# A change to a kernel

A Trainium2 kernel in raw Bass. Each change is traced through the code before it is run; then its result is given, and at the end why.

## The inputs

From the reference program:

~~~python
D_MODEL = 1024
BATCH = 1
SEQ = 256
DEPTH = 1
ROPE_THETA = 500000.0
EPS = 1e-6
Q_BLOCK = 128
A_HEADS = 8
A_KV_HEADS = 2
A_HEAD_DIM = 64
A_ROT_DIM = A_HEAD_DIM // 4
IDX_HEADS = 8
IDX_DIM = 64
IDX_ROT_DIM = IDX_DIM // 4
INDEX_TOPK_MAX = 256
B_HEADS = 8
B_Q_RANK = 256
B_KV_RANK = 128
B_NOPE_DIM = 64
B_ROPE_DIM = 32
B_V_DIM = 64
D_FF = 2816
CONV_WIDTH = 3
A_Q_W = A_HEADS * A_HEAD_DIM
A_KV_W = A_KV_HEADS * A_HEAD_DIM
IDX_Q_W = IDX_HEADS * IDX_DIM
B_OUT_W = B_HEADS * B_V_DIM
IN_SPLITS = [A_Q_W, A_KV_W, A_KV_W, IDX_Q_W, IDX_DIM, IDX_HEADS,
             B_Q_RANK, B_KV_RANK, B_ROPE_DIM, D_MODEL, D_MODEL]
IN_PROJ_W = int(sum(IN_SPLITS))
IN_OFFSETS = [int(o) for o in np.cumsum(IN_SPLITS)[:-1]]
DEPTH_2 = 2
N_MIXERS = 2
N_A_LAYERS = (DEPTH_2 + 1) // 2
N_B_LAYERS = DEPTH_2 // 2
HGRN_EXPAND = 128
HGRN_HEADS = D_MODEL // HGRN_EXPAND
HGRN_FDIM = HGRN_HEADS * HGRN_EXPAND
HGRN_IDIM = D_MODEL // HGRN_HEADS
HGRN_CHUNK = 64
ATTN_HEADS = 8
def setup_inputs(seed=0):
    out = dict(first_inputs(seed))
    for name, value in second_inputs(seed + 1).items():
        if name != "x":
            out[name + "_2"] = value
    return out
def setup_inputs(seed=0):
    import zlib
    import numpy as np
    out = dict(_drawn_inputs(seed))
    spreads = {}
    factors = {'idx_k_norm_g': 3.418,
     'q_a_norm_g': 8.0,
     'kv_a_norm_g': 8.0,
     'norm_ffn_g': 3.147,
     'conv_b': 5.811,
     'norm_mix_2': 3.91,
     'norm_ffn_2': 3.038,
     'hgrn_lb_logits_2': 6.549,
     'hgrn_out_norm_2': 4.887,
     'final_norm_2': 2.829}
    for name, (base, spread) in spreads.items():
        noise = np.random.default_rng([zlib.crc32(name.encode()), seed]).standard_normal(out[name].shape)
        drawn = base * np.exp(spread * noise) if base else spread * noise
        out[name] = __import__('jax').numpy.asarray(drawn.astype(out[name].dtype))
    for name, factor in factors.items():
        out[name] = (out[name] * factor).astype(out[name].dtype)
    return out
~~~

## The kernel

This version passes the check below. Parts that the changes do not touch are left out, as marked.

~~~python
import math
from contextlib import ExitStack
import concourse.bass as bass
import numpy as np
from concourse import mybir
F32 = mybir.dt.float32
F32R = mybir.dt.float32r
I32 = mybir.dt.int32
ALU = mybir.AluOpType
ACT = mybir.ActivationFunctionType
AX_X = mybir.AxisListType.X
P = 128
S = 256
TT = S // P
D = 1024
DC = D // P
NF = 2816
PAIRS = NF // 256
HEADS = 8
# ... lines 20 to 23 left out
MOBA_SCALE = 128 ** -0.5
EPS = 1e-6
# ... lines 26 to 42 left out
NEAR = 32
# ... lines 44 to 63 left out
def plan_granules():
    g, at = [], {}
    def mark(name):
        at[name] = len(g)
# ... lines 68 to 133 left out
    return g, at
def build(nc, a, out):
    granules, G = plan_granules()
# ... lines 137 to 142 stand in the diff
            return ctx.enter_context(nc.sbuf_tensor(name, shape, dt))
        raw = sb("raw", [P, RING, GW])
        w_hi = sb("w_hi", [P, RING, GW], F32R)
        w_lo = sb("w_lo", [P, RING, GW], F32R)
        x_both = sb("x_both", [P, DC, 2, S], F32R)
        x_hi, x_lo = x_both[:, :, 0, :], x_both[:, :, 1, :]
        hid_hi = sb("hid_hi", [P, 4, S], F32R)
        hid_lo = sb("hid_lo", [P, 4, S], F32R)
# ... lines 151 to 155 left out
        stat = sb("stat", [P, 196])
# ... lines 157 to 159 left out
        ps = ctx.enter_context(nc.psum_tensor("ps", [P, 8, 512], F32))
# ... lines 161 to 197 left out
        scaled = region(6144, TT, D)
        squared = region(8192, TT, D)
# ... lines 200 to 211 left out
        qm_T = region(0, HEADS, S)
        km_T = region(2048, HEADS, S)
# ... lines 214 to 217 left out
        ssq = stat[:, 0:18]
        var = stat[:, 18:36]
        rstd = stat[:, 36:54]
# ... lines 221 to 233 left out
        ssq_half, var_half = stat[:, 160:178], stat[:, 178:196]
# ... lines 235 to 238 left out
        names = """small_in mix_in first_in second_in first_hi first_lo gate_scale first_x taps_in pos_in posrow_in const_in shapes_in gain_in table_in masks_in final_in final2_in bias_out bias_in out_done
# ... lines 240 to 242 left out
            row_ready half_turned half_hi half_lo grow_in last_gate og_part og_scaled f_half f_sum q_half q_sum
            proj_copied gate_copied ssq6_ready var6_ready rstd6_ready c_scaled idx_ready qk_ready kr_ready
            group_done group_copied uq_part dots_done relu_done relu_used qb_copied qb_ready kv_copied v_copied
            scores_done neg_ready exp_done prob_ready probT_done probT_copied pv_done o_copied
            ohi_ready olo_ready
# ... lines 248 to 254 stand in the diff
        block = ctx.enter_context(nc.Block())
        def granule_views(n):
            name, layer, k0, kc, c0, cols = granules[n]
            dst = raw[:, n % RING, 0:kc * cols].rearrange("p (c n) -> p c n", c=kc)
            return dst, cols
        def turned(k, t, half):
            return (0 if k in (1, 4) else 4) + 2 * half + t
        EARLY_BANKS = (4, 6)
        early = ps[:, 4:8:2, :]
        def step(k, t, half):
            return 4 * (k - 1) + 2 * t + half + 1
# ... lines 266 to 272 left out
        def half_row(half):
            return slice(512 * half, 512 * half + 512)
        def f32(ap):
            return ap.bitcast(F32)
# ... lines 277 to 284 left out
        def _(sp):
            def load(n, i=None, step=None):
# ... lines 287 to 291 left out
                if i is None:
                    src = w[k0 * P:(k0 + kc) * P, c0:c0 + cols]
                elif step == "columns":
                    src = w[k0 * P:(k0 + kc) * P, bass.ds(sp.snap(i * 512 + c0), cols)]
                else:
                    src = w[bass.ds(sp.snap(i * 512 + k0 * P), kc * P), c0:c0 + cols]
# ... lines 298 to 341 left out
        def _(pool):
            then = Chain(pool, s["pool_step"])
            def power(src, dst, ready, n, signal):
                w = src.shape[1]
                pool.wait_ge(ready, n)
                pool.tensor_tensor(dst, src, minus_half[:, 0:w], ALU.pow).then_inc(signal, 1)
# ... lines 348 to 388 left out
            pool.wait_ge(s["pv_done"], 16)
            gain(2, a["norm_ffn_g"][0])
            inverse_rms(1)
# ... lines 392 to 406 stand in the diff
                pool.wait_ge(s["ssq_ready"], 6 + 2 * t)
                pool.tensor_tensor(h[:, t, :], scaled[:, t, :], rstd[:, 4 + t:5 + t].broadcast_to((P, D)), ALU.mult).then_inc(s["h_final"], 1)
            pool.memset(near.rearrange("p a b -> p (a b)"), 0.0)
            pool.memset(pairs.rearrange("p a b c -> p (a b c)"), 0.0).then_inc(s["pairs_zero"], 1)
            pool.wait_ge(s["row_ready"], step(3, 1, 1))
# ... lines 412 to 416 left out
            pool.wait_ge(s["row_ready"], step(5, 1, 1))
            gain(6, a["norm_mix_2"][1])
            pool.wait_ge(s["bias_out"], 16)
            for r in range(0, P, COPIES):
                pool.wait_ge(s["products_done"], G["ffn1"] + 3 + 3 * (r // COPIES))
# ... lines 422 to 424 left out
            pool.wait_ge(s["row_ready"], step(6, 1, 1))
# ... lines 426 to 429 left out
        def _(act):
            then = Chain(act, s["act_step"])
            def hi(n, i=None):
                more, turns = (0, 0) if i is None else (6 * i, 32 * i)
                _, _, _, kc, _, cols = granules[n]
                act.wait_ge(raw_in[n % RING], turns + 16 * (n // RING + 1))
                if n >= RING:
                    act.wait_ge(s["products_done"], more + (n - RING + 1))
                act.activation(w_hi[:, n % RING, 0:kc * cols], raw[:, n % RING, 0:kc * cols], ACT.Copy).then_inc(s["hi_ready"], 1)
# ... lines 439 to 441 left out
            def first_operand_hi(c0, c1):
                for c in range(c0, c1):
                    if c % 2 == 0:
                        act.wait_ge(s["xt_done"], c // 2 + 1)
                    act.activation(x_hi[:, c, :], ps[:, c // 2, 256 * (c % 2):256 * (c % 2) + 256], ACT.Copy,
                                   scale=vcol[:, 0, V_MIX1 + c:V_MIX1 + c + 1]).then_inc(s["xhi_ready"], 1)
# ... lines 448 to 451 left out
            def square(m, t, c):
                base, columns = ADDED[m]
                act.wait_ge(s["h_added"], base + ((2 if c == 0 else 3 + t) if columns else 2 * t + c + 1))
                col = 2 * m + t
                acc = (ssq if c else ssq_half)[:, col:col + 1]
                act.activation(xn[:, t, half_row(c)], h[:, t, half_row(c)], ACT.Square, accum_out=acc).then_inc(
                    s["ssq_ready" if c else "half_ready"], 1)
            def units(first, count, psum_scores, copy_o, extra):
                def exps(u):
                    act.wait_ge(s["neg_ready"], u + 1)
                    for j in range(2):
                        src, dst = psum_scores(u, j)
                        ins = act.activation(dst, src, ACT.Exp, scale=-1.0,
                                             bias=neg_max[:, 2 * (u % 2) + j:2 * (u % 2) + j + 1],
                                             accum_out=row_sum[:, 2 * (u % 2) + j:2 * (u % 2) + j + 1])
                    ins.then_inc(s["exp_done"], 1)
                def output(u):
                    act.wait_ge(s["pv_done"], u + 1)
                    copy_o(u)
                def turned_probs(u):
                    act.wait_ge(s["probT_done"], u + 1)
                    n, dst = prob_T_of(u)
                    act.activation(dst, ps[:, u % 2, 0:n], ACT.Copy).then_inc(s["probT_copied"], 1)
                if first == 0:
                    exps(0)
                    exps(1)
                    copy_gate(0, G["gate0"] + 1, 6)
                    for u in range(0, count, 2):
                        extra(u)
                        if u >= 2:
                            output(u - 2)
                        if u + 2 < count:
                            exps(u + 2)
                        if u >= 2:
                            output(u - 1)
                        turned_probs(u)
                        if u + 2 < count:
                            exps(u + 3)
                        turned_probs(u + 1)
                        extra(u + 1)
                    output(count - 2)
                    output(count - 1)
                    return
                for u in range(first, first + count):
                    if u + 1 < first + count:
                        exps(u + 1)
                    if u > first:
                        output(u - 1)
                    turned_probs(u)
                    extra(u)
                output(first + count - 1)
# ... lines 503 to 761 left out
                    post(10, n0 + 28, n0 + 31)
            def hi_next(n, i=None):
                if n < G["end"]:
# ... lines 765 to 786 stand in the diff
            act.dma_start(masks, a["pair_masks"]).then_inc(s["masks_in"], 16)
            for j in range(4):
                act.wait_ge(s["products_done"], nf + j + 1)
                act.activation(K[:, 2 * j:2 * j + 2, :], fq_sums(j)[:, :, S:2 * S], ACT.Copy).then_inc(s["f_half"], 1)
                hi(nf + 3 + j)
                act.wait_ge(s["f_sum"], j + 1)
                act.activation(K[:, 2 * j:2 * j + 2, :], K[:, 2 * j:2 * j + 2, :], ACT.Sigmoid).then_inc(s["f_sig"], 1)
            for j in range(4):
                act.wait_ge(s["products_done"], nf + 5 + j)
                act.activation(Q[:, 2 * j:2 * j + 2, :], fq_sums(4 + j)[:, :, S:2 * S], ACT.Copy).then_inc(s["q_half"], 1)
# ... lines 797 to 801 left out
            def copy_block(b):
                bank = 4 + 2 * (b % 2)
                act.wait_ge(s["products_done"], nf + 8 + 2 * b + 2)
                c = 512 * (b % 2)
                dst = (inp if b < 2 else ogate)[:, :, c:c + 512]
                act.activation(dst, ps[:, bank:bank + 2, :], ACT.Copy if b < 2 else ACT.Sigmoid).then_inc(
                    s["inp_copied"] if b < 2 else s["og_copied"], 1)
            def copy_gate_tile(t):
                act.wait_ge(s["og_part"] if t == 0 else s["products_done"], 1 if t == 0 else nf + 16)
                act.activation(ogate[:, t, 512:D], ps[:, 6 + t, :], ACT.Sigmoid).then_inc(s["og_copied"], 1)
# ... lines 812 to 818 left out
            def copy_corner(level, s0, n):
                act.wait_ge(s["pairs_done"], level + 1)
                src = ps[s0:s0 + n, 2:3, :] if n == NEAR else ps[s0:s0 + n, 0:2, :]
# ... lines 822 to 838 left out
            act.activation(pairs_x, ps[:, 4:6, :].rearrange("p a (b c) -> p (a b) c", c=P), ACT.Copy).then_inc(s["cross_copied"], 1)
            def square_out(t):
                act.wait_ge(s["o_done"], t + 1)
                for c in range(2):
                    acc = (ssq if c else ssq_half)[:, 8 + t:9 + t]
                    act.activation(xn[:, t, half_row(c)], ps[:, t + 2 * c, :], ACT.Square, accum_out=acc).then_inc(
# ... lines 845 to 851 left out
            hi(nh + 10)
            operand_hi(4, 1, 0)
            operand_hi(4, 1, 1)
            hi(nh + 11)
            border(5, 5, G["ffn1"])
# ... lines 857 to 867 stand in the diff
                    act.activation(v_m[:, :, 0:512], ps[:, 0:2, :], ACT.Copy).then_inc(s["mv_copied"], 1)
                    return
                for t in range(TT):
                    act.wait_ge(s["mv_part"] if t == 0 else s["products_done"], 1 if t == 0 else nm + 12)
                    act.activation(v_m[:, t, 512:D], ps[:, 6 + t, :], ACT.Copy).then_inc(s["mv_copied"], 1)
# ... lines 873 to 875 left out
            def first_exps(u):
                act.wait_ge(s["neg_ready"], u + 1)
                for j in range(2):
                    src, dst = scores2(u, j)
                    ins = act.activation(dst, src, ACT.Exp, scale=-1.0, bias=neg_max[:, j:j + 1], accum_out=row_sum[:, j:j + 1])
                ins.then_inc(s["exp_done"], 1)
            def copy_o2(u):
                t, j = (u - 16) % 2, (u - 16) // 2
                dst = (hid_hi if j < 2 else x_hi)[:, 2 * j:2 * j + 2, P * t:P * t + P]
                act.activation(dst,
                               ps[:, 4 + u % 2, 0:256].rearrange("p (a b) -> p a b", a=2), ACT.Copy).then_inc(s["mo_hi"], 1)
# ... lines 887 to 905 stand in the diff
            border(7, 7, G["ffn2"])
            ffn(G["ffn2"], 2)
            def scale_half(t):
                act.wait_ge(s["rstd_ready"], 17 + t)
                act.wait_ge(s["half_scaled"], t + 1)
                act.activation(h[:, t, 0:512], scaled[:, t, 0:512], ACT.Copy, scale=rstd[:, 16 + t:17 + t]).then_inc(s["out_a"], 1)
            for t in range(TT):
                act.wait_ge(s["last_added"], 2 * t + 2)
                act.activation(xn[:, t, 0:512], h[:, t, 0:512], ACT.Square, accum_out=ssq_half[:, t:t + 1]).then_inc(s["half_ready"], 1)
                act.wait_ge(s["last_added"], 2 * t + 3)
                if t == 1:
                    act.activation(xn[:, 1, 512:768], h[:, 1, 512:768], ACT.Square, accum_out=ssq_third).then_inc(s["half_ready"], 1)
                    act.wait_ge(s["last_added"], 6)
                    act.activation(xn[:, 1, 768:D], h[:, 1, 768:D], ACT.Square, accum_out=ssq[:, 17:18]).then_inc(s["ssq_ready"], 1)
                else:
                    act.activation(xn[:, 0, 512:D], h[:, 0, 512:D], ACT.Square, accum_out=ssq[:, 16:17]).then_inc(s["ssq_ready"], 1)
# ... lines 922 to 926 left out
        def _(dve):
            then = Chain(dve, s["dve_step"])
            def lo(n, i=None):
                _, _, _, kc, _, cols = granules[n]
                sl = slice(0, kc * cols)
                dve.wait_ge(s["hi_ready"], (n + 1) if i is None else 6 * i + (n + 1))
                dve.tensor_tensor(w_lo[:, n % RING, sl], raw[:, n % RING, sl], f32(w_hi[:, n % RING, sl]), ALU.subtract).then_inc(s["lo_ready"], 1)
            def lo_of(*ns):
                for n in ns:
                    lo(n)
# ... lines 937 to 945 left out
            def operand_lo(k, t, half, scale=1.0):
                dve.wait_ge(s["half_hi"], step(k, t, half))
                at = (slice(None), slice(4 * half, 4 * half + 4), slice(P * t, P * t + P))
                dve.scalar_tensor_tensor(x_lo[at], ps[:, turned(k, t, half), :].rearrange("p (a b) -> p a b", a=4), scale,
                                         f32(x_hi[at]), ALU.mult, ALU.subtract).then_inc(s["half_lo"], 1)
# ... lines 951 to 953 left out
                dve.tensor_scalar(var[:, c:c + 1], ssq[:, c:c + 1], 1.0 / D, EPS, ALU.mult, ALU.add).then_inc(s["var_ready"], 1)
# ... lines 955 to 969 left out
            def add(t, c, bank):
                hv = h[:, t, half_row(c)]
                return dve.tensor_tensor(hv, ps[:, bank, :], hv, ALU.add).then_inc(s["h_added"], 1)
            def add_columns(n0, bank):
                dve.wait_ge(s["products_done"], n0 + 2)
                dve.tensor_tensor(h[:, :, 0:512], ps[:, bank:bank + 2, :], h[:, :, 0:512], ALU.add).then_inc(s["h_added"], 2)
# ... lines 976 to 994 left out
            def down_ready(n_last, parts, t, c):
                if t == 0:
                    dve.wait_ge(s["part_done" if c else "column_done"], parts if c else 1 if parts == 4 else 2)
                elif c == 0:
                    dve.wait_ge(s["part_done"], parts + 1)
                else:
                    dve.wait_ge(s["products_done"], n_last + 1)
# ... lines 1002 to 1156 left out
            def units(first, count, hidden, after):
                def probs(u):
                    c = 2 * (u % 2)
                    dve.wait_ge(s["exp_done"], u + 1)
                    then(dve.reciprocal(row_inv[:, c:c + 2], row_sum[:, c:c + 2]))
                    for j in range(2):
                        if u < 16:
                            p = prob[:, u % 2, j, :]
                        else:
                            p = probm[:, u % 2, j, 0:(P if (u - 16) % 2 == 0 else S)]
                        ins = dve.tensor_scalar(p, p, row_inv[:, c + j:c + j + 1], None, ALU.mult)
                    ins.then_inc(s["prob_ready"], 1)
                if first == 0:
                    maxima(0)
                    maxima(1)
                    largest()
                    probs(0)
                    probs(1)
                    largest()
                    for u in range(0, count, 2):
                        if u + 2 < count:
                            maxima(u + 2)
                            maxima(u + 3)
                            probs(u + 2)
                        if u >= 2:
                            after(u - 2)
                        if u + 2 < count:
                            probs(u + 3)
                        if u >= 2:
                            after(u - 1)
                        hidden(u)
                    return
                for u in range(first, first + count):
                    probs(u)
                    after(u)
                    if u + 1 < first + count:
                        maxima(u + 1)
                    hidden(u)
# ... lines 1195 to 1287 left out
            def ffn(n0, f):
# ... lines 1289 to 1362 left out
                if f == 0:
                    hidden(9)
                    take(10, 0)
                    post_lo(9)
                    conv_taps(10, 0)
                    take(10, 1)
# ... lines 1369 to 1376 stand in the diff
                if n < G["end"]:
# ... lines 1378 to 1401 stand in the diff
                for half in range(2):
# ... lines 1403 to 1415 stand in the diff
                operand_lo(3, 1, half)
            dve.wait_ge(s["lo_ready"], nf + 1)
            lo_of(nf + 1, nf + 2)
            def sum_halves(dst, j, ready, signal):
                dve.wait_ge(s[ready], j + 1)
# ... lines 1421 to 1447 left out
            at = 0
# ... lines 1449 to 1498 left out
            dve.wait_ge(s["rstd_ready"], 9)
# ... lines 1500 to 1506 left out
            dve.wait_ge(s["rstd_ready"], 10)
# ... lines 1508 to 1514 left out
            operand_lo(4, 1, 1)
            lo(nh + 11)
            no = G["hout"]
            add_columns(no, 4)
            border(5, 5, G["ffn1"], out_adds(no, 6, 6))
# ... lines 1520 to 1526 stand in the diff
                dve.wait_ge(s["mo_hi"], u - 15)
                dst = slice(P * t, P * t + P)
                hi_part, lo_part = (hid_hi, hid_lo) if j < 2 else (x_hi, x_lo)
# ... lines 1530 to 1538 stand in the diff
            def mout_adds(t):
                for c in range(2):
                    dve.wait_ge(s["part_done"] if t == 0 else s["products_done"], 9 + c if t == 0 else no + 3 + c)
# ... lines 1542 to 1544 left out
            def add_last(t, c, part=None):
                if (t, c) == (1, 1) and part is None:
                    dve.wait_ge(s["products_done"], G["end"] - 1)
                elif part == 1:
                    dve.wait_ge(s["products_done"], G["end"])
# ... lines 1550 to 1555 left out
            def half_variances(t):
                dve.wait_ge(s["half_ready"], HALVES[8] + t + 1)
                then(dve.tensor_scalar(var_half[:, t:t + 1], ssq_half[:, t:t + 1], 1.0 / D, EPS, ALU.mult, ALU.add))
            def last_variance(t):
                dve.wait_ge(s["ssq_ready"], 17 + t)
                dve.scalar_tensor_tensor(var[:, 16 + t:17 + t], ssq[:, 16 + t:17 + t], 1.0 / D, var_half[:, t:t + 1],
                                         ALU.mult, ALU.add).then_inc(s["var_ready"], 1)
            def scale_by_gain(t):
                dve.wait_ge(s["last_added"], (2, 4)[t])
                dve.tensor_tensor(scaled[:, t, 0:512], h[:, t, 0:512], g_final[:, 0:512], ALU.mult).then_inc(s["half_scaled"], 1)
# ... lines 1566 to 1588 left out
        def _(pe):
            parts = ((x_hi, w_hi), (x_hi, w_lo), (x_lo, w_hi))
            hid_parts = ((hid_hi, w_hi), (hid_hi, w_lo), (hid_lo, w_hi))
            def split_ready(n, i=None):
                pe.wait_ge(s["lo_ready"], (n + 1) if i is None else 6 * i + (n + 1))
            def token_product(n, chunks, bank, first, last, ops=parts, i=None, ready=None, part=None, by_tile=False, closes=False):
# ... lines 1595 to 1614 left out
                if part != 0:
                    ins.then_inc(s["products_done"], 1)
            def token_tile(n, t, chunks, bank, first, last, ops=parts, ready=None, signals=(), between={}, by_column=False):
# ... lines 1618 to 1620 left out
                order = [(kk, c) for c in range(wide) for kk in range(kc)] if by_column else [(kk, c) for kk in range(kc) for c in range(wide)]
                for at, (kk, c) in enumerate(order):
                    for turn in between.get(at, ()):
                        turn_half(*turn)
                    if ready and c == 0:
# ... lines 1626 to 1631 stand in the diff
                        ins.then_inc(s["part_done"], 1)
# ... lines 1633 to 1648 stand in the diff
                    out = ps[:, bank + f, :].rearrange("p (a b) -> p a b", a=2)
                    for k in range(DC):
                        pe.matmul(out, w_hi[:, n % RING, 256 * k + P * f:256 * k + P * f + P], x_both[:, k, :, :],
                                  start=(k == 0), stop=False)
            def joined_low(n, bank, i=None):
                split_ready(n, i)
                for f in range(2):
                    for k in range(DC):
                        ins = pe.matmul(ps[:, bank + f, 0:S], w_lo[:, n % RING, 256 * k + P * f:256 * k + P * f + P], x_hi[:, k, :],
                                        start=False, stop=(k == DC - 1))
                ins.then_inc(s["products_done"], 1)
# ... lines 1660 to 1671 stand in the diff
                                  start=(k == 0 and t == 0), stop=False)
            def feature_low(n, banks):
                split_ready(n)
# ... lines 1675 to 1678 left out
                ins.then_inc(s["products_done"], 1)
            def stage_by_feature(n, k_turn, free=None, turns_after=2):
                ready = operand_ready(k_turn)
                banks = ((0, 1), (2, 3), EARLY_BANKS)
                for g in range(3):
                    if g == turns_after:
                        for half in range(2):
# ... lines 1686 to 1695 stand in the diff
            def keep_busy(bank, count, operand):
                for _ in range(count):
                    pe.matmul(ps[:, bank, 0:P], operand, operand, start=True, stop=True)
# ... lines 1699 to 1709 left out
            def turn_half(k, t, half):
                pe.wait_ge(s["row_ready"], step(k, t, half))
                for c in range(4):
                    ins = pe.transpose(ps[:, turned(k, t, half), P * c:P * c + P], xn[:, t, 512 * half + P * c:512 * half + P * c + P], ident)
                ins.then_inc(s["half_turned"], 1)
            def operand_ready(k):
                def ready(t, c):
                    if c % 4 == 0:
                        pe.wait_ge(s["half_lo"], step(k, t, c // 4))
# ... lines 1719 to 1938 left out
            for t in range(TT):
                for c in range(2):
                    token_tile(ba + c, t, 0, 2 * c, True, True, signals=(3,) if t == 0 else (),
                               between={2: [(1, 0, c)]} if t == 1 else {},
                               ready=out_ready if c == 0 else None)
            def out_product(n0, bank0, bank1, k, early, late):
                ready = operand_ready(k)
# ... lines 1946 to 1957 left out
            def ffn(n0, f, k_turn):
                def up(p, n, i=None):
                    twice = 0 if i is None else 4 * i
                    for half in range(2):
# ... lines 1962 to 1969 stand in the diff
                    token_product(n, 2 * (p % 2), 4, p == 0, last, hid_parts, i=i, by_tile=last, closes=closes)
                def first_down_high_first(n):
                    for x, w in ((hid_hi, w_hi), (hid_hi, w_lo), (hid_lo, w_hi)):
                        if w is w_lo:
                            split_ready(n)
                        elif x is hid_hi:
                            pe.wait_ge(s["hhi_ready"], 4)
                            pe.wait_ge(s["hi_ready"], n + 1)
                        else:
                            pe.wait_ge(s["hlo_ready"], 4)
                        for kk in range(2):
                            for t in range(TT):
                                for c in range(2):
                                    w0 = D * kk + 512 * c
                                    ins = pe.matmul(ps[:, 4 + 2 * c + t, :], x[:, kk, P * t:P * t + P], w[:, n % RING, w0:w0 + 512],
                                                    start=(x is hid_hi and w is w_hi and kk == 0), stop=False)
                    ins.then_inc(s["products_done"], 1)
                def last_down_high_first(p, n):
# ... lines 1988 to 1994 stand in the diff
                            split_ready(n)
                        for c in range(2):
# ... lines 1997 to 2004 stand in the diff
                    token_tile(n, t, 2 * (p % 2), 4, False, p == PAIRS - 1, hid_parts, signals=signals, between=between, by_column=True)
                stage_by_feature(n0, k_turn, free=20 if f == 2 else None)
                pe.wait_ge(s["up_taken"], 2 * PAIRS * f + 2)
# ... lines 2008 to 2024 left out
                    down(10, n0 + 32, last=True)
                    return
                down_tile(9, n0 + 31, 0)
# ... lines 2028 to 2034 stand in the diff
            ffn(G["ffn0"], 0, 2)
            nf = G["hf"]
            stage_by_feature(nf, 3, turns_after=3)
# ... lines 2038 to 2040 left out
            def products(level):
                if level >= 1:
                    pe.wait_ge(s["x_ready"], level)
                if level < 6:
                    n, first, apart, bank = NEAR, range(0, P, NEAR), 0, level % 2
                    if level >= 2:
                        pe.wait_ge(s["pairs_used"], level - 1)
                elif level == 6:
                    n, first, apart, bank = NEAR, (0, 64), NEAR, 2
                else:
                    n, first, apart, bank = 64, (0,), 64, 0
                    pe.wait_ge(s["pairs_used"], 6)
                q = Q if level == 0 else QA
                for t in range(TT):
                    for head in range(HEADS):
                        at = n * (HEADS * t + head)
# ... lines 2057 to 2062 left out
            for n in range(8):
                if n in (0, 2):
                    pe.wait_ge(s["q_sum"], 2 if n == 0 else 3)
                block_n, bank = n // 2, 4 + 2 * (n // 2 % 2)
# ... lines 2067 to 2086 left out
            def values(t):
                for head in range(HEADS):
                    dst = ps[:, t + 2 * (head // 4), P * (head % 4):P * (head % 4) + P]
# ... lines 2090 to 2096 left out
            values(1)
            token_tile(nh + 7, 1, 4, 6, False, True, between={1: [(4, 0, 0)], 2: [(4, 0, 1)]})
            out_product(G["hout"], 4, 6, 4, [(4, 1, 0), (4, 1, 1)], {1: [(5, 0, 0)], 2: [(5, 0, 1)]})
# ... lines 2100 to 2108 stand in the diff
                    for x, ready in ((x_hi, "half_hi"), (x_lo, "half_lo")):
                        pe.wait_ge(s[ready], step(6, t, g))
                        for k in range(4):
                            pe.matmul(ps[:, t, :], x[:, 4 * g + k, P * t:P * t + P], w_hi[:, (nm + g) % RING, 512 * k:512 * k + 512],
                                      start=(g == 0 and k == 0 and x is x_hi), stop=False)
            def values_low(t, g):
# ... lines 2115 to 2118 left out
                if t == 1:
                    ins.then_inc(s["products_done"], 1)
# ... lines 2121 to 2128 left out
            qk_product(0)
            qk_product(1)
            qk_product(2)
# ... lines 2132 to 2138 stand in the diff
                    ins = pe.matmul(dst, qm_T[:, head, P * t:P * t + P], km_T[:, head, 0:n], start=True, stop=True)
                return ins
            def values2(u):
# ... lines 2142 to 2147 stand in the diff
                    for k in range(kt):
                        at = P * (kt * hh + k)
                        ins = pe.matmul(ps[:, 4 + u % 2, P * hh:P * hh + P], v_m[:, k, P * head:P * head + P],
                                        flat[:, at:at + P], start=(k == 0), stop=(k == kt - 1))
                return ins
            def filler2(u):
                if u < 20:
# ... lines 2155 to 2161 stand in the diff
                            ins.then_inc(s["mv_part"], 1)
                if u == 21:
                    pe.wait_ge(s["mo_lo"], 4)
                    for t in range(TT):
                        pe.wait_ge(s["mv_copied"], 2 + t)
# ... lines 2167 to 2172 left out
            pe.wait_ge(s["mv_copied"], 1)
            units(16, 8, scores2, values2, lambda u: (probm, 1 + (u - 16) % 2), filler2)
            for t in range(TT):
                pe.wait_ge(s["mo_lo"], 7 + t)
                for c in range(2):
                    token_tile(G["mout"] + 2 + c, t, 4, (6, 2)[c], False, True, signals=(3,) if t == 0 else (),
                               between={1: [(7, 0, 0)], 2: [(7, 0, 1)]} if (t, c) == (1, 1) else {})
# ... lines 2180 to 2200 left out
~~~

## The check

Each version is built for the chip and then run in the instruction-level simulator with its race detector on. The run must end, and the outputs must be finite and agree with the reference within bounds. A version can fail by a data race, a semaphore race, a deadlock, NaN or inf, wrong values, a read of memory that it has not written, or a refusal by the build. The simulator fills memory that was never written with NaN and refuses most reads of bytes that still belong to an earlier tile.

## Change 1, to the kernel above

~~~diff
--- before.py
+++ after.py
@@ -137,6 +137,7 @@
     RING = 3
     GW = 2048
     QK = (2, 3, 4, 5, 6, 7, 8, 9)
+    QK_BANKS = (6, 2, 4, 6, 6, 6, 6, 6)
     ahead2 = {16: (8,), 17: (9,), 18: (10,), 19: (11,), 20: (12,), 21: (13, 14), 22: (15,)}
     with ExitStack() as ctx:
         def sb(name, shape, dt=F32):
@@ -248,7 +249,7 @@
             up_half up_taken conv_first conv_step conv_done mo_lo ob_lo part_done column_done b_gated a_gated masks_ready gated hid_ready hhi_ready hlo_ready
             f_sig f_ready q_ready x_ready pairs_zero pairs_done pairs_used pairs_copied
             cross_done cross_copied inp_copied og_copied o_done lb_ready
-            mqk_copied mv_copied mv_part mo_hi dve_step act_step pool_step""".split()
+            mqk_part mqk_half low_half hi_half mqk_copied mv_copied mv_part mo_hi dve_step act_step pool_step""".split()
         s = {n: ctx.enter_context(nc.semaphore(n)) for n in names}
         raw_in = [ctx.enter_context(nc.semaphore(f"raw_in{i}")) for i in range(RING)]
         x_in = [ctx.enter_context(nc.semaphore(f"x_in{i}")) for i in range(TT)]
@@ -392,15 +393,18 @@
             pool.wait_ge(s["row_ready"], step(2, 1, 1))
             gain(3, a["norm_mix_2"][0])
             for t in range(TT):
-                power(var[:, 6 + t:7 + t], rstd[:, 6 + t:7 + t], s["var_ready"], 6 + 2 * t, s["rstd_ready"])
+                power(var[:, 6 + t:7 + t], rstd[:, 6 + t:7 + t], s["var_ready"], 5 + 2 * t, s["rstd_ready"])
                 if t == 0:
                     n = G["hf"]
                     pool.wait_ge(s["row_ready"], step(3, 0, 1))
                     pool.wait_ge(s["hi_ready"], n + 1)
                     pool.wait_ge(s["lo_ready"], n)
-                    pool.tensor_tensor(w_lo[:, n % RING, :], raw[:, n % RING, :], f32(w_hi[:, n % RING, :]), ALU.subtract).then_inc(s["lo_ready"], 1)
+                    pool.wait_ge(s["low_half"], 1)
+                    sl = slice(0, GW // 2)
+                    pool.tensor_tensor(w_lo[:, n % RING, sl], raw[:, n % RING, sl], f32(w_hi[:, n % RING, sl]), ALU.subtract).then_inc(s["lo_ready"], 1)
             for t in range(TT):
                 power(var[:, 4 + t:5 + t], rstd[:, 4 + t:5 + t], s["var_ready"], 8, s["rstd_ready"])
+            pool.wait_ge(s["half_lo"], step(3, 1, 1))
             for t in range(TT):
                 pool.wait_ge(s["rstd_ready"], 7 + t)
                 pool.wait_ge(s["scaled_done"], 2 * t + 2)
@@ -765,22 +769,30 @@
                     hi(n, i)
             ffn(f0, 0)
             nf = G["hf"]
-            def square_both(t):
-                for c in range(2):
-                    square(2, t, c)
-                for c in range(2):
-                    n = 2 * t + c
-                    act.wait_ge(s["scaled_done"], n + 1)
-                    acc = (ssq if c else ssq_half)[:, 6 + t:7 + t]
-                    act.activation(squared[:, t, half_row(c)], scaled[:, t, half_row(c)], ACT.Square, accum_out=acc).then_inc(
-                        s["ssq_ready" if c else "half_ready"], 1)
+            def square_scaled(t, c):
+                act.wait_ge(s["scaled_done"], 2 * t + c + 1)
+                acc = (ssq if c else ssq_half)[:, 6 + t:7 + t]
+                act.activation(squared[:, t, half_row(c)], scaled[:, t, half_row(c)], ACT.Square, accum_out=acc).then_inc(
+                    s["ssq_ready" if c else "half_ready"], 1)
+            def hi_by_feature(n, f):
+                act.wait_ge(raw_in[n % RING], 16 * (n // RING + 1))
+                act.wait_ge(s["products_done"], n - RING + 1)
+                src = raw[:, n % RING, :].rearrange("p (k n) -> p k n", k=DC)[:, :, P * f:P * f + P]
+                dst = w_hi[:, n % RING, :].rearrange("p (k n) -> p k n", k=DC)[:, :, P * f:P * f + P]
+                act.activation(dst, src, ACT.Copy).then_inc(s["hi_ready" if f else "hi_half"], 1)
             hi(nf)
-            square_both(0)
+            for c in range(2):
+                square(2, 0, c)
+            for c in range(2):
+                square_scaled(0, c)
             hi(nf + 1)
             for half in range(2):
                 operand_hi(3, 0, half)
-            hi(nf + 2)
-            square_both(1)
+            square(2, 1, 0)
+            hi_by_feature(nf + 2, 0)
+            square(2, 1, 1)
+            square_scaled(1, 0)
+            hi_by_feature(nf + 2, 1)
             for half in range(2):
                 operand_hi(3, 1, half)
             act.dma_start(g_final[:, :], a["final_norm_2"].partition_broadcast(P)).then_inc(s["final2_in"], 16)
@@ -857,11 +869,16 @@
             ffn(G["ffn1"], 1)
             border(6, 6, G["mq"])
             nm = G["mq"]
-            def copy_qk(i):
-                n = nm + QK[i]
-                act.wait_ge(s["products_done"], n + 1)
-                dst = (km_T if i % 2 else qm_T)[:, 2 * (i // 2):2 * (i // 2) + 2, :].rearrange("p a b -> p (a b)")
-                act.activation(dst, ps[:, 6 + i % 2, :], ACT.Copy, scale=1.0 if i % 2 else MOBA_SCALE).then_inc(s["mqk_copied"], 1)
+            def copy_qk(i, half):
+                if half == 0:
+                    act.wait_ge(s["mqk_part"], i + 1)
+                else:
+                    act.wait_ge(s["products_done"], nm + QK[i] + 1)
+                dst = (km_T if i % 2 else qm_T)[:, 2 * (i // 2) + half, :]
+                act.activation(dst, ps[:, QK_BANKS[i] + half, S:2 * S], ACT.Copy, scale=1.0 if i % 2 else MOBA_SCALE).then_inc(s["mqk_half"], 1)
+            def copy_qk_both(i):
+                for half in range(2):
+                    copy_qk(i, half)
             def copy_v(b):
                 if b == 0:
                     act.wait_ge(s["products_done"], nm + 2)
@@ -887,19 +904,22 @@
             hi(nm + 3)
             copy_v(0)
             hi(nm + 4)
-            copy_qk(0)
+            copy_qk_both(0)
             hi(nm + 5)
-            copy_qk(1)
+            copy_qk_both(1)
             hi(nm + 6)
-            copy_qk(2)
+            copy_qk_both(2)
             first_exps(16)
+            copy_qk(3, 0)
             hi(nm + 7)
-            copy_qk(3)
+            copy_qk(3, 1)
             def fill_work2(u):
+                if u < 20:
+                    copy_qk(u - 12, 0)
                 for n in ahead2.get(u, ()):
                     hi(nm + n)
                 if u < 20:
-                    copy_qk(u - 12)
+                    copy_qk(u - 12, 1)
                 if u == 20:
                     copy_v(1)
             units(16, 8, scores2, copy_o2, fill_work2)
@@ -1369,8 +1389,8 @@
                     lo(n0 + 31)
                     conv_taps(10, 1)
                     hidden(10)
+                    lo(n0 + 32)
                     post_lo(10)
-                    lo(n0 + 32)
                 else:
                     post(10, n0 + 31)
             def lo_next(n, i=None):
@@ -1378,24 +1398,25 @@
                     lo(n, i)
             ffn(f0, 0)
             nf = G["hf"]
-            def add_scaled(t):
-                for c in range(2):
-                    down_ready(nf - 1, 4, t, c)
-                    add(t, c, 4 + 2 * c + t)
+            def add_row(t, c):
+                down_ready(nf - 1, 4, t, c)
+                add(t, c, 4 + 2 * c + t)
+            def by_final_gain(t):
                 for c in range(2):
                     dve.wait_ge(s["h_added"], 5 + 2 * t + c)
                     dve.tensor_tensor(scaled[:, t, half_row(c)], h[:, t, half_row(c)], g_final[:, half_row(c)], ALU.mult).then_inc(s["scaled_done"], 1)
             def both_variances(t):
                 v, q = slice(4 + t, 5 + t), slice(6 + t, 7 + t)
                 dve.wait_ge(s["half_ready"], 3 + 2 * t)
-                then(dve.tensor_scalar(var_half[:, v], ssq_half[:, v], 1.0 / D, EPS, ALU.mult, ALU.add))
+                dve.tensor_scalar(var_half[:, v], ssq_half[:, v], 1.0 / D, EPS, ALU.mult, ALU.add)
+                then(dve.tensor_scalar(var_half[:, q], ssq_half[:, v], EPS / D, EPS * EPS, ALU.mult, ALU.add))
                 dve.wait_ge(s["ssq_ready"], 5 + 2 * t)
-                then(dve.scalar_tensor_tensor(var[:, v], ssq[:, v], 1.0 / D, var_half[:, v], ALU.mult, ALU.add))
-                then(dve.tensor_scalar(var_half[:, q], var[:, v], EPS, None, ALU.mult))
+                then(dve.scalar_tensor_tensor(var_half[:, q], ssq[:, v], EPS / D, var_half[:, q], ALU.mult, ALU.add))
                 dve.wait_ge(s["half_ready"], 4 + 2 * t)
                 then(dve.scalar_tensor_tensor(var_half[:, q], ssq_half[:, q], 1.0 / D, var_half[:, q], ALU.mult, ALU.add))
                 dve.wait_ge(s["ssq_ready"], 6 + 2 * t)
-                dve.scalar_tensor_tensor(var[:, q], ssq[:, q], 1.0 / D, var_half[:, q], ALU.mult, ALU.add).then_inc(s["var_ready"], 2)
+                dve.scalar_tensor_tensor(var[:, q], ssq[:, q], 1.0 / D, var_half[:, q], ALU.mult, ALU.add).then_inc(s["var_ready"], 1)
+                dve.scalar_tensor_tensor(var[:, v], ssq[:, v], 1.0 / D, var_half[:, v], ALU.mult, ALU.add).then_inc(s["var_ready"], 1)
             def scale_both(t):
                 dve.wait_ge(s["rstd_ready"], 5 + t)
                 dve.wait_ge(s["grow_in"], 32)
@@ -1403,13 +1424,23 @@
                     sl = half_row(half)
                     dve.scalar_tensor_tensor(xn[:, t, sl], scaled[:, t, sl], rstd[:, 6 + t:7 + t], g_row[:, sl],
                                              ALU.mult, ALU.mult).then_inc(s["row_ready"], 1)
+            dve.wait_ge(s["hi_ready"], nf + 1)
+            dve.tensor_tensor(w_lo[:, nf % RING, GW // 2:GW], raw[:, nf % RING, GW // 2:GW], f32(w_hi[:, nf % RING, GW // 2:GW]),
+                              ALU.subtract).then_inc(s["low_half"], 1)
             dve.wait_ge(s["final_in"], 16)
-            add_scaled(0)
+            add_row(0, 0)
+            add_row(0, 1)
+            by_final_gain(0)
             both_variances(0)
             scale_both(0)
-            for half in range(2):
-                operand_lo(3, 0, half)
-            add_scaled(1)
+            add_row(1, 0)
+            operand_lo(3, 0, 0)
+            operand_lo(3, 0, 1)
+            add_row(1, 1)
+            by_final_gain(1)
+            dve.wait_ge(s["scaled_done"], 4)
+            dve.tensor_tensor_reduce(squared[:, 1, 512:D], scaled[:, 1, 512:D], scaled[:, 1, 512:D], 1.0, 0.0, ALU.mult, ALU.add,
+                                     accum_out=ssq[:, 7:8]).then_inc(s["ssq_ready"], 1)
             both_variances(1)
             scale_both(1)
             for half in range(2):
@@ -1520,7 +1551,18 @@
             ffn(G["ffn1"], 1)
             border(6, 6, G["mq"], down_adds(G["mq"] - 1, 7))
             nm = G["mq"]
-            lo_of(nm + 3, nm + 4, nm + 5, nm + 6)
+            def sum_qk(i, half):
+                dve.wait_ge(s["mqk_half"], 2 * i + half + 1)
+                dst = (km_T if i % 2 else qm_T)[:, 2 * (i // 2) + half, :]
+                dve.scalar_tensor_tensor(dst, ps[:, QK_BANKS[i] + half, 0:S], 1.0 if i % 2 else MOBA_SCALE, dst,
+                                         ALU.mult, ALU.add).then_inc(s["mqk_copied"], 1)
+            lo_of(nm + 3, nm + 4)
+            for i in range(2):
+                sum_qk(i, 0)
+                sum_qk(i, 1)
+                lo(nm + 5 + i)
+            sum_qk(2, 0)
+            sum_qk(2, 1)
             maxima(16)
             def output_lo(u):
                 t, j = (u - 16) % 2, (u - 16) // 2
@@ -1530,9 +1572,17 @@
                 dve.tensor_tensor(lo_part[:, 2 * j:2 * j + 2, dst], ps[:, 4 + u % 2, 0:256].rearrange("p (a b) -> p a b", a=2),
                                   f32(hi_part[:, 2 * j:2 * j + 2, dst]), ALU.subtract).then_inc(s["mo_lo"], 1)
             def hidden2(u):
+                lo(nm + u - 9)
                 if u > 16:
                     output_lo(u - 1)
-            units(16, 8, hidden2, lambda u: lo(nm + u - 9))
+                if u < 20:
+                    sum_qk(u - 12, 0)
+            def after2(u):
+                if u == 16:
+                    sum_qk(3, 0)
+                if u <= 20:
+                    sum_qk(u - 13, 1)
+            units(16, 8, hidden2, after2)
             lo(nm + 15)
             output_lo(23)
             no = G["mout"]
@@ -1626,6 +1676,8 @@
                         ready(t, chunks + kk)
                     w0 = kk * cols + 512 * c
                     for q, (x, w) in enumerate(ops):
+                        for turn in between.get((at, q), ()):
+                            turn_half(*turn)
                         ins = pe.matmul(ps[:, bank + 2 * c + t, :], x[:, chunks + kk, P * t:P * t + P], w[:, n % RING, w0:w0 + 512],
                                         start=(first and kk == 0 and q == 0), stop=(last and kk == kc - 1 and q == 2))
                     if at in signals:
@@ -1633,16 +1685,6 @@
                 if t == 1:
                     ins.then_inc(s["products_done"], 1)
                 return ins
-            def feature_product(n, bank, i=None, ready=None):
-                split_ready(n, i)
-                for f in range(2):
-                    for k in range(DC):
-                        if ready and f == 0:
-                            ready(k)
-                        for q, (x, w) in enumerate(parts):
-                            ins = pe.matmul(ps[:, bank, S * f:S * f + S], w[:, n % RING, 256 * k + P * f:256 * k + P * f + P],
-                                            x[:, k, :], start=(k == 0 and q == 0), stop=(k == DC - 1 and q == 2))
-                ins.then_inc(s["products_done"], 1)
             def joined_high(n, bank, i=None):
                 pe.wait_ge(s["hi_ready"], (n + 1) if i is None else 6 * i + (n + 1))
                 for f in range(2):
@@ -1660,12 +1702,19 @@
             def feature_both(n, bank, i=None):
                 joined_high(n, bank, i)
                 joined_low(n, bank, i)
-            def feature_high(n, banks, t, ready=None, f_turns={}):
-                pe.wait_ge(s["hi_ready"], n + 1)
+            def feature_high(n, banks, t, ready=None, turns={}, halves=False):
+                if halves:
+                    pe.wait_ge(s["hi_half"], 1)
+                else:
+                    pe.wait_ge(s["hi_ready"], n + 1)
                 at_t = slice(P * t, P * t + P)
                 for f in range(2):
                     out = ps[:, banks[f], :].rearrange("p (a b) -> p a b", a=2)
+                    if halves and f == 1:
+                        pe.wait_ge(s["hi_ready"], n + 1)
                     for k in range(DC):
+                        for turn in turns.get((f, k), ()):
+                            turn_half(*turn)
                         if ready and f == 0:
                             ready(t, k)
                         pe.matmul(out[:, :, at_t], w_hi[:, n % RING, 256 * k + P * f:256 * k + P * f + P], x_both[:, k, :, at_t],
@@ -1686,10 +1735,9 @@
                             turn_half(k_turn, 1, half)
                     if g == 1 and free:
                         pe.wait_ge(s["h_added"], free)
-                    feature_high(n + g, banks[g], 0, ready if g == 0 else None)
-                if turns_after == 3:
-                    for half in range(2):
-                        turn_half(k_turn, 1, half)
+                    late = g == 2 and turns_after == 3
+                    feature_high(n + g, banks[g], 0, ready if g == 0 else None, halves=late,
+                                 turns={(0, 7): [(k_turn, 1, 0)], (1, 4): [(k_turn, 1, 1)]} if late else {})
                 for g in range(3):
                     feature_high(n + g, banks[g], 1, ready if g == 0 else None)
                     feature_low(n + g, banks[g])
@@ -1962,8 +2010,11 @@
                         if p >= 1:
                             pe.wait_ge(s["up_taken"], twice + 2 * (PAIRS * f + p - 1) + half + 1)
                         joined_high(n + half, 2 * half, i)
-                    for half in range(2):
-                        joined_low(n + half, 2 * half, i)
+                        if f == 0:
+                            joined_low(n + half, 2 * half, i)
+                    if f != 0:
+                        for half in range(2):
+                            joined_low(n + half, 2 * half, i)
                 def down(p, n, i=None, last=False, closes=False):
                     first = 3 + PAIRS * f + p + 1
                     pe.wait_ge(s["hlo_ready"], first if i is None else 2 * i + first)
@@ -1988,7 +2039,7 @@
                     at = 3 + PAIRS * f + p + 1
                     pe.wait_ge(s["hhi_ready"], at)
                     pe.wait_ge(s["hi_ready"], n + 1)
-                    for x, w in ((hid_hi, w_hi), (hid_lo, w_hi), (hid_hi, w_lo)):
+                    for x, w in ((hid_hi, w_hi), (hid_hi, w_lo), (hid_lo, w_hi)):
                         if x is hid_lo:
                             pe.wait_ge(s["hlo_ready"], at)
                         if w is w_lo:
@@ -1997,8 +2048,8 @@
                             for kk in range(2):
                                 w0 = D * kk + 512 * c
                                 ins = pe.matmul(ps[:, 4 + 2 * c, :], x[:, 2 * (p % 2) + kk, 0:P], w[:, n % RING, w0:w0 + 512],
-                                                start=False, stop=(w is w_lo and kk == 1))
-                            if w is w_lo:
+                                                start=False, stop=(x is hid_lo and kk == 1))
+                            if x is hid_lo:
                                 ins.then_inc(s["part_done" if c else "column_done"], 1)
                 def down_tile(p, n, t, signals=(), between={}):
                     pe.wait_ge(s["hlo_ready"], 3 + PAIRS * f + p + 1)
@@ -2028,7 +2079,7 @@
                 last_down_high_first(10, n0 + 32)
                 down_tile(9, n0 + 31, 1)
                 if f == 0:
-                    down_tile(10, n0 + 32, 1, signals=(1,), between={3: [(k_turn + 1, 0, 0)]})
+                    down_tile(10, n0 + 32, 1, signals=(1,), between={(3, 1): [(k_turn + 1, 0, 0)]})
                     turn_half(k_turn + 1, 0, 1)
                 else:
                     down_tile(10, n0 + 32, 1, signals=(1,), between={1: [(k_turn + 1, 0, 0)], 2: [(k_turn + 1, 0, 1)]})
@@ -2100,9 +2151,20 @@
             ffn(G["ffn1"], 1, 5)
             nm = G["mq"]
             def qk_product(i):
-                if i >= 2:
-                    pe.wait_ge(s["mqk_copied"], i - 1)
-                feature_product(nm + QK[i], 6 + i % 2)
+                n = nm + QK[i]
+                pe.wait_ge(s["hi_ready"], n + 1)
+                for f in range(2):
+                    if i >= 3:
+                        pe.wait_ge(s["mqk_copied"], (2 * (i - 1) if i > 3 else 0) + f + 1)
+                    bank = QK_BANKS[i] + f
+                    out = ps[:, bank, :].rearrange("p (a b) -> p a b", a=2)
+                    for k in range(DC):
+                        pe.matmul(out, w_hi[:, n % RING, 256 * k + P * f:256 * k + P * f + P], x_both[:, k, :, :], start=(k == 0), stop=False)
+                    split_ready(n)
+                    for k in range(DC):
+                        ins = pe.matmul(ps[:, bank, 0:S], w_lo[:, n % RING, 256 * k + P * f:256 * k + P * f + P], x_hi[:, k, :],
+                                        start=False, stop=(k == DC - 1))
+                    ins.then_inc(s["products_done"] if f else s["mqk_part"], 1)
             def values_high(t):
                 for g in range(2):
                     pe.wait_ge(s["hi_ready"], nm + g + 1)
@@ -2132,7 +2194,7 @@
             def scores2(u):
                 t, j = (u - 16) % 2, (u - 16) // 2
                 n = P if t == 0 else S
-                pe.wait_ge(s["mqk_copied"], 2 * j + 2)
+                pe.wait_ge(s["mqk_copied"], 4 * j + 4)
                 for hh in range(2):
                     head = 2 * j + hh
                     dst = ps[:, 2 + u % 2, n * hh:n * hh + n]
@@ -2142,6 +2204,8 @@
                 t, j = (u - 16) % 2, (u - 16) // 2
                 kt = 1 + t
                 pe.wait_ge(s["mv_copied"], 1 if j < 2 else 2 + t)
+                if j == 0:
+                    pe.wait_ge(s["mqk_copied"], 5 + t)
                 flat = probm_T[:, u % 2].rearrange("p a b c -> p (a b c)")
                 for hh in range(2):
                     head = 2 * j + hh
@@ -2155,7 +2219,7 @@
                     qk_product(u - 12)
                 if u == 20:
                     for t in range(TT):
-                        pe.wait_ge(s["mqk_copied"], 7 + t)
+                        pe.wait_ge(s["mqk_copied"], 15 + t)
                         token_tile(nm + 10, t, 0, 6, True, False)
                         ins = token_tile(nm + 11, t, 4, 6, False, True)
                         if t == 0:
~~~

### Trace

1. The diff, in order:
- Adds `QK_BANKS` and the semaphores `mqk_part mqk_half low_half hi_half`.
- Pool: `power` on `var[:,6+t]` waits `var_ready` 5+2t. Pool makes only half of `w_lo` for granule nf, after `low_half`. A `half_lo` wait is added before `h` is rewritten.
- ACT: `square_both` is split into `square` and `square_scaled`, and `hi(nf + 2)` into two calls of `hi_by_feature`. The second-half square of `scaled[:,1]` disappears from ACT.
- ACT: `copy_qk` goes by half, with `mqk_half`.
- DVE: `lo(n0+32)` moves ahead of `post_lo(10)`. `add_scaled` is split, `both_variances` is rewritten, and half of `w_lo` moves in. A `tensor_tensor_reduce` writes `ssq[:,7:8]` and increments `ssq_ready`.
- DVE: `sum_qk` is new, and `lo` moves within the last units.
- PE: turns may sit inside a tile; `feature_product` goes; `feature_high` gains halves; `up` and `last_down_high_first` are reordered; `qk_product` is rewritten; waits on `mqk_copied` are renumbered.

2. Are `var_ready` counts still right? The old increment of 2 took 4 to 6 and then to 8. Now var[q] gives 5 and var[v] gives 6 for t=0; then 7 and 8 for t=1. All four come from DVE in its order. Pool waits 5 and 7 for `var[:,6]` and `var[:,7]`, and 8 for both `var[:,4:6]`. Each wait names its writer.

3. Granule nf's low part: DVE waits `hi_ready` nf+1, writes columns 1024 to 2047, and increments `low_half`. Pool waits `low_half` 1 and `lo_ready` n, writes columns 0 to 1023, then brings `lo_ready` to nf+1. DVE's next `lo` follows `dve.wait_ge(s["lo_ready"], nf + 1)`. The two halves are disjoint, and a reader at nf+1 has both through Pool's wait. This closes.

4. Half-granule nf+2: `hi_by_feature(n,0)` raises `hi_half` to 1, and the second raises `hi_ready` to nf+3. `feature_high(..., halves=late)` takes f=0 after `hi_half` 1 and waits `hi_ready` n+1 before f=1. The second tile pass (t=1) starts with the ordinary `hi_ready` wait. Fine.

5. The counts of `half_ready` and `ssq_ready` around `both_variances`. For t=0 the waits are `half_ready` 3, `ssq_ready` 5, `half_ready` 4, `ssq_ready` 6. ACT supplies them by `square(2,0,0)` (half 3), `square(2,0,1)` (ssq 5), `square_scaled(0,0)` (half 4), `square_scaled(0,1)` (ssq 6). These are one engine in FIFO order, so each value has one meaning.

6. For t=1, ACT's printed order is `square(2, 1, 0)` (half 5), `hi_by_feature(nf + 2, 0)`, `square(2, 1, 1)` (ssq +1), `square_scaled(1, 0)` (half 6), `hi_by_feature(nf + 2, 1)`. The other increment of `ssq_ready` now comes from DVE: `dve.tensor_tensor_reduce(... accum_out=ssq[:, 7:8]).then_inc(s["ssq_ready"], 1)`. So from 6, value 7 can be reached by ACT's `square(2,1,1)` or by DVE's reduce. Is one ordered after the other?

7. What the reduce waits for: `dve.wait_ge(s["scaled_done"], 4)`. `scaled_done` is incremented by DVE's own `by_final_gain(1)`, which waits `h_added` up to 8, DVE's own adds. Neither names ACT's `square(2,1,1)`. That ACT square waits only for `h_added`, and has `hi_by_feature(nf+2,0)` in front of it, which waits `raw_in` and `products_done` nf. Nothing makes ACT finish it before DVE reaches the reduce, and nothing makes it start after.

8. Does `both_variances(1)` close it? Its first wait is `half_ready` 5, which ACT's `square(2,1,0)` meets; that instruction precedes `square(2,1,1)` on ACT, so it orders nothing later. Then comes `dve.wait_ge(s["ssq_ready"], 7)`, followed by the read of `ssq[:, 5:6]`. The wait for `half_ready` 6, which would imply `square(2,1,1)` by ACT's FIFO order, stands after that read. So with the reduce early, `ssq_ready` is 7 by DVE's own increment, and `ssq[:,5:6]` is read while ACT may not have written it. The Trainium skill's overview says that engines run in parallel and synchronise only through semaphores, so no other order exists. The count 7 can be reached by two unordered increments.

9. The waits at 8 are sound: `ssq_ready` 8 in DVE and Pool's `ssq_ready` 6+2t = 8 for t=1 need both increments.

10. The remaining places. `last_down_high_first`: the stop and the `part_done`/`column_done` signals move to `x is hid_lo`, now the last pass, so counts hold. `down_tile` keys `(3,1)` match `between.get((at, q), ())`. `var_half[:, v]` loses its `then`, but several chained DVE instructions stand before its read, and DVE's queue is strict FIFO.

11. The `qk` part. Banks: i=0 uses 6,7; i=1 uses 2,3; i=2 uses 4,5; i=3 uses 6,7 again after `mqk_copied` 1 and 2 (`sum_qk(0,f)`). For i=4 the waits are 7 and 8, met by `sum_qk(3,0)` and `(3,1)`; for i=7, 13 and 14, met by `sum_qk(6,·)`. `scores2(16)` waits 4, so banks 2 and 3 are read out. `values2` at u=16 waits 5 for bank 4 and at u=17 waits 6 for bank 5. `scores2` at j=3 waits 16, the last sum. At u=20 the banks 6 and 7 wait 15 and 16.

12. Is there a cycle there? DVE's `after2(16)` takes `sum_qk(3,0)` and `(3,1)`, needing `mqk_half` 7 and 8. ACT's `copy_qk(3,·)` come before its `units`, after `first_exps(16)`, which needs only `maxima(16)`. At u=17, `after2` takes `sum_qk(4,1)` after `hidden2(16)` took `sum_qk(4,0)`, matching ACT's `fill_work2(16)`. No cycle shows. The PE line issuing `qk_product(3)` is left out.

13. Weighing: deadlock and wrong counts are not seen. The one fault is `ssq_ready` at 7, incremented by ACT and by DVE without order. Its consequence may be a stale `ssq[:,5:6]` and an unordered read of it, but the ambiguous wait comes before that read. It exists on every schedule as an ordering fault, whichever increment wins. The forecast is a semaphore race on `ssq_ready`.

Verdict before the run: it fails with a semaphore race (chance of passing: 6 in 100).

### Result

The version failed with a data race.

~~~text
RaceCondition: Single-core race (core 0)
READ(stat) without proper synchronization with prior op WRITE(stat) which is Activation instruction #317, but this READ is only synchronized with Activation instructions through #315.
Prior Instruction I-1285 : ACT Activation wait:S[h_added]>=8 out=[dt.float32@xn_set+1536:[[2048, 128], [1, 512]], dt.float32@stat_set+5:[[196, 128], [1, 1]]] in=[dt.float32@h_set+1536:[[2048, 128], [1, 512]], 0, 1, 0] func=ActivationFunctionType.Square  update:S[ssq_ready]++1
Current Instruction I-2824 : DVE TensorScalarPtr wait:S[ssq_ready]>=7 out=[dt.float32@stat_set+185:[[196, 128], [1, 1]]] in=[dt.float32@stat_set+5:[[196, 128], [1, 1]], 0.0000000009765625, dt.float32@stat_set+185:[[196, 128], [1, 1]]] op0=AluOpType.mult reverse0=False op1=AluOpType.add reverse1=False apply_transpose=False is_tensor_scalar_addr=False is_scalar_tensor_tensor=True is_tensor_tensor_scan=False negate_second_output=False  update:S[dve_step]++1
~~~

## Trying a fix

Step 8 found it. ACT #317, I-1285, is `square(2,1,1)` writing `stat` column 5; the reader, I-2824, waits `ssq_ready` 7, which the reduce's increment can supply, so it is ordered only through #315. The reduce must raise that count after ACT's increment.

~~~diff
--- before.py
+++ after.py
@@ -1440,4 +1440,5 @@
             by_final_gain(1)
             dve.wait_ge(s["scaled_done"], 4)
+            dve.wait_ge(s["ssq_ready"], 7)
             dve.tensor_tensor_reduce(squared[:, 1, 512:D], scaled[:, 1, 512:D], scaled[:, 1, 512:D], 1.0, 0.0, ALU.mult, ALU.add,
                                      accum_out=ssq[:, 7:8]).then_inc(s["ssq_ready"], 1)
~~~

At the new wait only ACT can have brought `ssq_ready` to 7, and the reduce then brings it to 8. The later wait at 7 keeps one meaning. No cycle appears: ACT's square needs `h_added` 8 and `products_done` nf, both already behind DVE's last add. No count or space changes. The remaining risk is a second fault in the attention part or in left-out lines that this message hid. Chance of passing: 84 in 100.

The patched version passed the check.

The run confirms that the wait removes the reported race; the patched version was not run on a chip. The patch cures the fault, and the change's layout stays. It gives up the overlap of DVE's reduce with ACT's `square(2, 1, 1)`. Waiting for `half_ready` 6 and `ssq_ready` 8 before the read in `both_variances(1)` would likely also do, and would let the reduce run early; no run tested it.

## Why change 1 failed

The deciding rule comes from the message and the skill's overview: engines order each other only through semaphores, so a read of another engine's data needs a wait that cannot be met before the write has finished, whether through the writer's own increment or through one ordered after it.

The kernel before the change had all these increments on ACT in `square_both`, so 7 meant that column 5 was written.

A chip could read a stale column and compute a wrong variance, depending on timing (not run).

The trace in hindsight. Steps 6 to 8 found the right instructions. Step 13 chose the wrong label: "but the ambiguous wait comes before that read". It took the wait at 7 to be ambiguous, though DVE's own increment had already met it: the last `then` before that wait stands on a DVE instruction after the reduce. Step 8 had already shown that `ssq[:,5:6]` is read with only `half_ready` 5 behind it, which is an unordered write and read of SBUF, so a data race was at least as well supported.

Step 10 closed `var_half[:, v]` on two reasons, and the second, "DVE's queue is strict FIFO", does not carry it: the skill's VectorE page says that even the DRAIN after each DVE op does not make a same-engine read-after-write safe. The first reason stands: the intervening DVE instructions, chained through `then`, protect the read. The patched version keeps these lines and passed.

To carry over. When an increment of a counting semaphore moves to a second engine, check each wait whose count it can reach, and which write that wait was guarding. An unordered read behind such a wait is a data race in its own right.
